# Rework of the second layer's MLP up-projection start and of the partial-sum handling in the HGRN output projection, with scheduling adjustments at kernel start

A Trainium2 kernel in Tile, reviewed for correctness before it was run.

## The reference

~~~python
import jax, jax.numpy as jnp
from jax import lax
import numpy as np
D_MODEL = 1024
BATCH = 1
SEQ = 1024
DEPTH = 2
N_MIXERS = 2
HEAD_DIM = 64
N_Q_HEADS = D_MODEL // HEAD_DIM
N_KV_HEADS = N_Q_HEADS // 4
GROUP = N_Q_HEADS // N_KV_HEADS
Q_DIM = N_Q_HEADS * HEAD_DIM
KV_DIM = N_KV_HEADS * HEAD_DIM
QKV_DIM = Q_DIM + 2 * KV_DIM
WINDOW = 128
BLOCK = 128
ROT_DIM = HEAD_DIM // 4
ROPE_THETA = 500000.0
NEG_INF = -1e30
HGRN_DK = 128
HGRN_HEADS = D_MODEL // HGRN_DK
HGRN_DV = D_MODEL // HGRN_HEADS
CHUNK = 64
D_FF = 4 * D_MODEL
NORM_EPS = 1e-5
N_ATTN_LAYERS = (DEPTH + N_MIXERS - 1) // N_MIXERS
N_HGRN_LAYERS = DEPTH // N_MIXERS
kernel_name = "hybrid_swa_sink_hgrn2_sqrelu"
def rmsnorm(x, gain):
    xf = x.astype(jnp.float32)
    y = xf * lax.rsqrt(jnp.mean(jnp.square(xf), axis=-1, keepdims=True) + NORM_EPS)
    return (y * gain.astype(jnp.float32)).astype(x.dtype)
def rotary_tables(positions):
    inv_freq = ROPE_THETA ** (-jnp.arange(0, ROT_DIM, 2, dtype=jnp.float32) / ROT_DIM)
    ang = positions.astype(jnp.float32)[..., None] * inv_freq
    return jnp.cos(ang), jnp.sin(ang)
def apply_partial_rotary(x, cos, sin):
    half = ROT_DIM // 2
    cos = cos.astype(x.dtype)
    sin = sin.astype(x.dtype)
    x1 = x[..., :half]
    x2 = x[..., half:ROT_DIM]
    return jnp.concatenate([x1 * cos - x2 * sin, x2 * cos + x1 * sin, x[..., ROT_DIM:]], axis=-1)
def sliding_window_attention(h, positions, w_qkv, b_qkv, sinks, w_o):
    bsz, seq, _ = h.shape
    nb = seq // BLOCK
    qkv = h @ w_qkv + b_qkv
    q = qkv[..., :Q_DIM].reshape(bsz, seq, N_KV_HEADS, GROUP, HEAD_DIM)
    k = qkv[..., Q_DIM:Q_DIM + KV_DIM].reshape(bsz, seq, N_KV_HEADS, HEAD_DIM)
    v = qkv[..., Q_DIM + KV_DIM:].reshape(bsz, seq, N_KV_HEADS, HEAD_DIM)
    cos, sin = rotary_tables(positions)
    q = apply_partial_rotary(q, cos[:, :, None, None, :], sin[:, :, None, None, :])
    k = apply_partial_rotary(k, cos[:, :, None, :], sin[:, :, None, :])
    qb = q.reshape(bsz, nb, BLOCK, N_KV_HEADS, GROUP, HEAD_DIM)
    def band(t):
        tp = jnp.pad(t, ((0, 0), (BLOCK, 0), (0, 0), (0, 0)))
        tp = tp.reshape(bsz, nb + 1, BLOCK, N_KV_HEADS, HEAD_DIM)
        return jnp.concatenate([tp[:, :-1], tp[:, 1:]], axis=2)
    kb = band(k)
    vb = band(v)
    scores = jnp.einsum('bnqkgd,bnskd->bnkgqs', qb, kb).astype(jnp.float32) * (HEAD_DIM ** -0.5)
    qi = jnp.arange(BLOCK)[:, None]
    kj = jnp.arange(2 * BLOCK)[None, :]
    delta = qi + BLOCK - kj
    key_pos = jnp.arange(nb)[:, None, None] * BLOCK + kj[None] - BLOCK
    mask = (delta >= 0) & (delta < WINDOW) & (key_pos >= 0)
    scores = jnp.where(mask[None, :, None, None], scores, NEG_INF)
    sink = sinks.astype(jnp.float32).reshape(1, 1, N_KV_HEADS, GROUP, 1, 1)
    m = jnp.maximum(jnp.max(scores, axis=-1, keepdims=True), sink)
    e = jnp.exp(scores - m)
    probs = e / (jnp.sum(e, axis=-1, keepdims=True) + jnp.exp(sink - m))
    out = jnp.einsum('bnkgqs,bnskd->bnqkgd', probs.astype(vb.dtype), vb)
    return out.reshape(bsz, seq, Q_DIM) @ w_o
def hgrn2_recurrence(h, lower_bound, w_in, g_norm, w_o):
    bsz, seq, _ = h.shape
    nc = seq // CHUNK
    q, f, i, g = jnp.split(h @ w_in, 4, axis=-1)
    q = jax.nn.silu(q.astype(jnp.float32))
    lb = lower_bound.astype(jnp.float32)
    forget = lb + (1.0 - lb) * jax.nn.sigmoid(f.astype(jnp.float32))
    k = 1.0 - forget
    log_f = jnp.log(forget)
    def to_chunks(t, d):
        return t.reshape(bsz, nc, CHUNK, HGRN_HEADS, d).transpose(1, 0, 3, 2, 4)
    xs = (to_chunks(q, HGRN_DK), to_chunks(k, HGRN_DK),
          to_chunks(i.astype(jnp.float32), HGRN_DV), to_chunks(log_f, HGRN_DK))
    causal = jnp.tril(jnp.ones((CHUNK, CHUNK), dtype=bool))
    def chunk_step(state, inp):
        qc, kc, vc, lc = inp
        b = jnp.cumsum(lc, axis=2)
        o_inter = jnp.einsum('bhtd,bhde->bhte', qc * jnp.exp(b), state)
        diff = b[:, :, :, None, :] - b[:, :, None, :, :]
        decay = jnp.exp(jnp.where(causal[None, None, :, :, None], diff, -jnp.inf))
        scores = jnp.einsum('bhtd,bhtsd,bhsd->bhts', qc, decay, kc)
        o_intra = jnp.einsum('bhts,bhse->bhte', scores, vc)
        b_last = b[:, :, -1]
        new_state = jnp.exp(b_last)[..., None] * state + jnp.einsum(
            'bhsd,bhse->bhde', kc * jnp.exp(b_last[:, :, None, :] - b), vc)
        return new_state, o_inter + o_intra
    state0 = jnp.zeros((bsz, HGRN_HEADS, HGRN_DK, HGRN_DV), jnp.float32)
    _, o = lax.scan(chunk_step, state0, xs)
    o = o.transpose(1, 0, 3, 2, 4).reshape(bsz, seq, HGRN_HEADS * HGRN_DV)
    o = rmsnorm(o, g_norm) * jax.nn.silu(g.astype(jnp.float32))
    return o.astype(h.dtype) @ w_o
def sqrelu_mlp(h, w_up, w_down):
    return jnp.square(jax.nn.relu(h @ w_up)) @ w_down
def setup_inputs(seed: int = 0) -> dict:
    key = jax.random.key(seed)
    ks = jax.random.split(key, 16)
    f32 = jnp.float32
    def nrm(k, shape, scale):
        return jax.random.normal(k, shape, f32) * scale
    x = jax.random.normal(ks[0], (BATCH, SEQ, D_MODEL), f32)
    positions = jnp.broadcast_to(jnp.arange(SEQ, dtype=jnp.int32)[None, :], (BATCH, SEQ))
    return {
        "x": x,
        "positions": positions,
        "mix_norm": 1.0 + nrm(ks[1], (DEPTH, D_MODEL), 0.02),
        "mlp_norm": 1.0 + nrm(ks[2], (DEPTH, D_MODEL), 0.02),
        "final_norm": 1.0 + nrm(ks[3], (D_MODEL,), 0.02),
        "attn_w_qkv": nrm(ks[4], (N_ATTN_LAYERS, D_MODEL, QKV_DIM), D_MODEL ** -0.5),
        "attn_b_qkv": nrm(ks[5], (N_ATTN_LAYERS, QKV_DIM), 0.02),
        "attn_sinks": nrm(ks[6], (N_ATTN_LAYERS, N_Q_HEADS), 0.5),
        "attn_w_o": nrm(ks[7], (N_ATTN_LAYERS, Q_DIM, D_MODEL), Q_DIM ** -0.5),
        "hgrn_w_in": nrm(ks[8], (N_HGRN_LAYERS, D_MODEL, 4 * D_MODEL), D_MODEL ** -0.5),
        "hgrn_g_norm": 1.0 + nrm(ks[9], (N_HGRN_LAYERS, HGRN_HEADS * HGRN_DV), 0.02),
        "hgrn_w_o": nrm(ks[10], (N_HGRN_LAYERS, HGRN_HEADS * HGRN_DV, D_MODEL), D_MODEL ** -0.5),
        "hgrn_lower_bounds": nrm(ks[11], (DEPTH, HGRN_HEADS * HGRN_DK), 0.1),
        "mlp_w_up": nrm(ks[12], (DEPTH, D_MODEL, D_FF), D_MODEL ** -0.5),
        "mlp_w_down": nrm(ks[13], (DEPTH, D_FF, D_MODEL), D_FF ** -0.5),
    }
def reference(x, positions, mix_norm, mlp_norm, final_norm, attn_w_qkv, attn_b_qkv, attn_sinks,
              attn_w_o, hgrn_w_in, hgrn_g_norm, hgrn_w_o, hgrn_lower_bounds, mlp_w_up, mlp_w_down):
    lbs = jnp.cumsum(jax.nn.softmax(hgrn_lower_bounds.astype(jnp.float32), axis=0), axis=0)
    lbs = lbs - lbs[0:1]
    for layer in range(DEPTH):
        j = layer // N_MIXERS
        h = rmsnorm(x, mix_norm[layer])
        if layer % N_MIXERS == 0:
            y = sliding_window_attention(h, positions, attn_w_qkv[j], attn_b_qkv[j],
                                         attn_sinks[j], attn_w_o[j])
        else:
            y = hgrn2_recurrence(h, lbs[layer], hgrn_w_in[j], hgrn_g_norm[j], hgrn_w_o[j])
        x = x + y.astype(x.dtype)
        h = rmsnorm(x, mlp_norm[layer])
        x = x + sqrelu_mlp(h, mlp_w_up[layer], mlp_w_down[layer]).astype(x.dtype)
    return rmsnorm(x, final_norm)
_drawn_inputs = setup_inputs
def setup_inputs(seed=0):
    import zlib
    import numpy as np
    out = dict(_drawn_inputs(seed))
    spreads = {}
    factors = {'mix_norm': 4.24,
     'final_norm': 8.943,
     'attn_sinks': 37.87,
     'hgrn_g_norm': 22.663,
     'hgrn_lower_bounds': 8.0,
     'mlp_norm': 5.717}
    for name, (base, spread) in spreads.items():
        noise = np.random.default_rng([zlib.crc32(name.encode()), seed]).standard_normal(out[name].shape)
        drawn = base * np.exp(spread * noise) if base else spread * noise
        out[name] = __import__('jax').numpy.asarray(drawn.astype(out[name].dtype))
    for name, factor in factors.items():
        out[name] = (out[name] * factor).astype(out[name].dtype)
    return out
~~~

## The kernel before

This version gave wrong values:

~~~text
output 0 (1, 1024, 1024): relative error 2.790e-01 (under 2e-2 is asked for); farthest at (0, 133, 86): 16.380094528198242 for -8.405688285827637
~~~

Parts that the change does not touch are left out, as marked.

~~~python
import heapq
from contextlib import ExitStack
import numpy as np
import concourse.bass as bass
import concourse.tile as tile
from concourse import mybir
from concourse.masks import make_identity
F32 = mybir.dt.float32
F32R = mybir.dt.float32r
I32 = mybir.dt.int32
AF = mybir.ActivationFunctionType
ALU = mybir.AluOpType
AX = mybir.AxisListType
P = 128
T = 1024
D = 1024
KT = D // P
NH = 2
TH = T // NH
FF = 4096
MT = FF // P
EPS = 1e-5
N_PAR = 8 * KT
NHQ = 16
NG = 4
HD = 64
ROT = 16
NBLK = T // P
BPH = NBLK // NH
NEG = -1e30
INV_FREQ = [float(v) for v in np.float32(500000.0) ** (-np.arange(0, ROT, 2, dtype=np.float32) / np.float32(ROT))]
MAGIC = 12582912.0
TWO_PI = (6.28125, 2029.0 / 2**20, 2 * np.pi - 6.28125 - 2029.0 / 2**20)
PI_DOWN = float(np.float32(3.1415925))
BUFS = {"a": 60, "t": 18, "m": 6, "sm": 8, "wr": 6, "wh": 5, "wl": 5, "p": 4, "q": 4}
CH = 64
LEVELS = 6
HOMES = "aaaaaaaaaaaa"
K_SPANS = ((-1, 3), (2, 6), (5, 8))
# ... lines 40 to 61 left out
class Buf:
# ... lines 63 to 76 left out
    def note(self, op, part, writes):
        if not writes:
            for k in part or (None,):
                self.readers.setdefault(k, []).append(op)
        elif part is None:
            self.writer, self.readers = {None: op}, {}
        else:
            for k in part:
                self.writer[k], self.readers[k] = op, []
    def handle(self):
        if self.tile is None:
            tag = f"{self.tag}_{self.slot}"
            self.tile = self.pool.tile(self.shape, self.dtype, tag=tag, name=self.name, bufs=1)
# ... lines 90 to 92 left out
class Op:
    __slots__ = ("ways", "tail", "bufs", "first", "before", "after", "banks", "table", "rank", "form", "index",
                 "wait", "ready", "engine", "begin", "end", "late", "then")
ENGINES = ("SP", "PE", "ACT", "DVE", "Pool")
LATENCY = {
    "SP": dict.fromkeys(ENGINES, 100.0),
    "PE": {"SP": 200.0, "PE": 0.0, "ACT": 197.0, "DVE": 196.0, "Pool": 250.0},
    "ACT": {"SP": 200.0, "PE": 260.0, "ACT": 0.0, "DVE": 141.0, "Pool": 165.0},
    "DVE": {"SP": 200.0, "PE": 250.0, "ACT": 128.0, "DVE": 127.0, "Pool": 203.0},
    "Pool": {"SP": 200.0, "PE": 190.0, "ACT": 75.0, "DVE": 74.0, "Pool": 102.0},
}
WEIGH = 1.0
DRAIN = {"whole": 200.0, "columns": 200.0}
LOAD, STORE = 3000.0, 2000.0
HALF = {"ACT": 125.0, "DVE": 105.0}
READERS = {"ACT": "DVE", "DVE": "ACT"}
TABLES = {AF.Sqrt: "sqrt", AF.Sin: "sin", AF.Exp: "exp", AF.Tanh: "exp"}
WAIT = 0.5
FIRST = {"SP": 700.0, "PE": 850.0, "ACT": 700.0, "DVE": 800.0, "Pool": 800.0}
TABLE, REUSE, PASSES = 1283.0, 200.0, 4
FULL = {512: 227.3, 256: 119.8}
LEAD = 100
WARM = 10
ROWS = 16
EVACUATE = 100
HK = KT // 2
FIRSTS = 2, 4
ORDER, AHEAD, HELD = (1, 5, 2, 6, 3, 7, 4), 2, (3, 7, 4)
class Schedule:
    def __init__(self):
        self.ops, self.tags, self.lead = [], {}, 0
    def tile(self, pool, bufs, shape, dtype, tag, name):
        return View(Buf(pool, bufs, shape, dtype, tag, name))
    def add(self, ways, outs, ins, tail=0.0, form=None, table=None):
        op = Op()
        op.ways, op.tail, op.form, op.table, op.index = ways, tail, form, table, len(self.ops)
        lead = self.lead
        if any(isinstance(v, View) and v.buf.tag == "p" for v in ins):
            lead = max(lead, EVACUATE)
        op.late = None
        op.rank, op.after, op.first = (len(self.ops) - lead, len(self.ops)), [], []
        before, bufs = set(), {}
        for views, writes in ((ins, False), (outs, True)):
# ... lines 136 to 155 left out
    def forward(self):
        free_at, pending, ready, done, form, table = dict(FIRST), {}, {}, [], None, None
        slots, queue = {}, {}
        for key, bufs in self.tags.items():
# ... lines 160 to 175 left out
        for op in self.ops:
            op.wait, op.ready, op.engine = len(op.before) + len(op.bufs), 0.0, None
        for op in self.ops:
            if op.wait == 0:
# ... lines 180 to 183 left out
        def better_elsewhere(op, e, t):
            waiting = sum(o.ways[e][1] for _, o in ready[e] if not o.engine and len(o.ways) == 1)
            for other, (_, cost) in op.ways.items():
                if other != e:
                    ahead = sum(o.ways[other][1] for r, o in ready.get(other, ()) if r < op.rank and not o.engine)
                    if max(t, free_at.get(other, 0.0)) + ahead + cost < t + op.ways[e][1] + WEIGH * waiting:
                        return True
            return False
# ... lines 192 to 323 left out
class Net:
    def __init__(self, ctx, tc, io):
# ... lines 326 to 329 left out
        self.pool = ctx.enter_context(tc.tile_pool(name="sb", bufs=1))
        self.pp = ctx.enter_context(tc.tile_pool(name="ps", bufs=1, space=bass.MemoryType.PSUM))
        self.dram = ctx.enter_context(tc.tile_pool(name="dr", bufs=1, space=bass.MemoryType.DRAM))
# ... lines 333 to 345 left out
        self.op("Pool", nc.gpsimd.affine_select, [self.ident], [zero], 300,
                self.ident, zero, [[-1, P]], ALU.not_equal, 1.0, base=0, channel_multiplier=1)
    def warm(self, zero, n=WARM, tag="p", cost=430.0):
        ps = self.psum(tag)
        for _ in range(n):
            self.op("PE", self.nc.tensor.matmul, [ps], [zero], cost, ps[:, :P], zero, zero, start=True, stop=True, form="whole")
    def tile(self, tag, bufs, shape, dt, pool=None):
        self.n += 1
        return self.s.tile(pool or self.pool, bufs, list(shape), dt, tag, f"{tag}{self.n}")
    def const(self, shape, dt=F32):
        return self.tile(f"c{self.n}", 1, shape, dt)
    def a(self, dt=F32, shape=(P, TH)):
        return self.tile("a", BUFS["a"], shape, dt)
    def t(self, dt=F32, shape=(P, TH), tag="t"):
        return self.tile(tag, BUFS[tag], shape, dt)
    def psum(self, tag="p"):
        return self.tile(tag, BUFS[tag], (P, TH), F32, self.pp)
    def op(self, engine, fn, outs, ins, cost, *args, tail=0.0, form=None, table=None, **kw):
        self.s.add({engine: self.call(fn, *args, **kw) + (cost,)}, outs, ins, tail, form, table)
    def call(self, fn, *args, **kw):
# ... lines 366 to 368 left out
    def keep(self, v):
        d = self.tile(f"d{self.n}", 1, (P, TH), F32, self.dram)
# ... lines 371 to 378 left out
    def act(self, out, in_, func, n=TH, bias=None, scale=1.0, accum=None, more=0.0):
        kw, cost = {}, (52 if in_.buf.tag in "pq" else 94) + n * 0.834 + more
        if bias is not None:
            kw["bias"] = bias
            cost += 95
        if not isinstance(scale, float):
            cost += 95
        if accum is not None:
            kw["accum_out"] = accum
            cost += 95
        self.op("ACT", self.nc.scalar.activation, [out] + [accum] * (accum is not None), [in_, bias, scale], cost,
                out, in_, func, scale=scale, table=TABLES.get(func), **kw)
    def copy(self, out, in_, n=TH, engines=("ACT",), psum=True, more=0.0):
        ways = {"ACT": self.call(self.nc.scalar.copy, out, in_) + ((52 if psum else 94) + n * 0.834 + more,)}
        ways["DVE"] = self.call(self.nc.vector.tensor_copy, out, in_) + (70 + n * (1.04 if psum else 0.52),)
        self.s.add({e: ways[e] for e in engines}, [out], [in_])
    def tt(self, e, out, x, y, alu, n=TH, more=0.0):
        cost = {"DVE": 70 + n * 1.04 + more, "Pool": 147 + n * 2.105}
        engines = ("DVE",) if e == "any" else (e,)
        ways = {e: self.call(self.engine(e).tensor_tensor, out, x, y, alu) + (cost[e],) for e in engines}
        self.s.add(ways, [out], [x, y])
    def stt(self, out, x, scalar, y, op0, op1, n=TH, more=0.0):
        self.op("DVE", self.nc.vector.scalar_tensor_tensor, [out], [x, scalar, y], 70 + n * 1.04 + more + 60 * isinstance(scalar, View),
                out, x, scalar, y, op0, op1)
    def ts(self, e, out, x, s1, s2, op0, op1=None, n=TH, psum=False):
# ... lines 404 to 406 left out
        self.op(e, self.engine(e).tensor_scalar, [out], [x, s1, s2], cost, out, x, s1, s2, op0, *rest)
    def mm(self, out, lhsT, rhs, start, stop, n=TH, rate=1.0, form="whole", late=(), **kw):
        cost = FULL.get(n, n / 2.25 + 4) if rate == 1.0 else n * rate / 2.4 + 4
        self.op("PE", self.nc.tensor.matmul, [out], [lhsT, rhs, *late], cost, out, lhsT, rhs, start=start, stop=stop, form=form, **kw)
    def mm3(self, out, w, x, start, stop, n=TH, **kw):
        (wh, wl), (xh, xl) = w, x
        self.mm(out, wh, xh, start, False, n, **kw)
        self.mm(out, wh, xl, False, False, n, **kw)
        self.mm(out, wl, xh, False, stop, n, **kw)
    def transpose(self, out, in_):
        self.op("PE", self.nc.tensor.transpose, [out], [in_, self.ident], 109, out, in_, self.ident, form="whole")
    def gain(self, which, kt):
        return self.par[:, which * KT + kt : which * KT + kt + 1]
    def raw(self, src):
        r = self.tile("wr", BUFS["wr"], (P, TH), F32)
        self.dma(r, src, 4 * P * TH)
        return r
    def weight_split(self, z, first=0):
        hi, lo = (self.tile(tag, BUFS[tag], (P, TH), F32R) for tag in ("wh", "wl"))
        c, n = slice(first, TH), TH - first
        self.copy(hi[:, c], z[:, c], n, psum=False)
        self.tt("any", lo[:, c], z[:, c], hi[:, c].bitcast(F32), ALU.subtract, n)
        return hi, lo
    def weight(self, src):
        self.s.lead = LEAD
        w = [self.weight_split(self.raw(src[:, c : c + TH])) for c in (0, TH)]
        self.s.lead = 0
        return w
    def blocks(self, w):
        return [(hi[:, c : c + P], lo[:, c : c + P]) for hi, lo in w for c in range(0, TH, P)]
    def split(self, src, new=None):
        hi, lo = ((new or self.a)(F32R) for _ in range(2))
        self.copy(hi, src, TH, psum=False)
        self.tt("any", lo, src, hi.bitcast(F32), ALU.subtract)
        return hi, lo
    def load_x(self, halves=range(NH)):
        self.x = self.x or [[None] * NH for _ in range(KT)]
        for hf in halves:
            for kt in range(KT):
                self.x[kt][hf] = self.a()
                self.dma(self.x[kt][hf], self.io["x"][hf, kt], 4 * P * TH)
    def sum_squares(self, tiles, n=TH):
        acc = None
        for x in tiles:
            sq = self.t()[:, :n]
            self.act(sq, x, AF.Square, n)
            if acc is not None:
                self.tt("any", acc, acc, sq, ALU.add, n)
            acc = sq if acc is None else acc
        return acc
    def token_rstd(self, acc, inner=1.0, outer=1.0, n=TH, keep=False, more=(), busy=(0, 0)):
        ps = self.psum("q")
        nb = n // P
        parts = [acc, *more]
        for i, z in enumerate(parts):
            for j in range(nb):
                first, last = (j == 0, j == nb - 1) if more else (True, True)
                self.mm(ps[:, j : j + 1], z[:, j * P : j * P + P], self.mean, i == 0 and first, i == len(parts) - 1 and last, P, 2,
                        skip_group_check=bool(more))
            if busy[i > 0]:
# ... lines 467 to 479 left out
    def lay_out(self):
        for v in (self.par, self.ones, self.ident, self.prev_mask, self.mean, self.eps, self.neg, *self.square[:1]):
            v.buf.handle()
        for tag in ("a", "t", "wr", "wh", "wl"):
            for k in range(BUFS[tag]):
                self.pool.tile([P, TH], F32, tag=f"{tag}_{k}", name=f"{tag}_first{k}", bufs=1)
    def spread(self, y, n=TH, r=None):
        r = (r or self.psum("q"))[:, :n]
        for j in range(n // P):
            self.mm(r[:, j * P : j * P + P], y[:, j : j + 1].to_broadcast([P, P]), self.ident, True, True, P, 4)
        return r
    def rstd(self, acc, inner=1.0, outer=1.0, n=TH):
        return self.spread(self.token_rstd(acc, inner, outer, n), n)
    def scaled(self, which, hf):
        h = []
        for kt in range(KT):
            x, gain = self.x[kt][hf], self.gain(which, kt)
            hi, lo = self.a(F32R), self.a(F32R)
            self.act(hi, x, AF.Copy, scale=gain)
            self.stt(lo, x, gain, hi.bitcast(F32), ALU.mult, ALU.subtract)
            h.append((hi, lo))
        return h, self.token_rstd(self.sum_squares([self.x[kt][hf] for kt in range(KT)]))
    def square_relu(self, m, hf, c, psum):
        r = c
        if psum:
            r = self.t()
            self.act(r, c, AF.Relu)
            self.stt(r, c, 0.0, r, ALU.max, ALU.mult)
        else:
            on_dve = self.call(self.nc.vector.scalar_tensor_tensor, c, c, 0.0, c, ALU.max, ALU.mult)[0]
            steps = [self.call(self.nc.scalar.activation, c, c, func)[0] for func in (AF.Relu, AF.Square)]
            def on_act():
                for step in steps:
                    step()
            self.s.add({"ACT": (on_act, 2 * (94 + TH * 0.834) + 150), "DVE": (on_dve, 70 + TH * 1.04)}, [c], [c])
        self.hid[m, hf] = self.keep(r)
    def gained(self, which, kt, hf):
# ... lines 517 to 519 left out
    def weigh(self, hf):
        y = self.token_rstd(self.sum_squares([self.x[kt][hf] for kt in range(KT)]))
        self.tt("DVE", self.square[hf], y, y, ALU.mult, 4)
        self.spill(hf)
# ... lines 524 to 530 left out
    def finish(self, which, upper_first=False, keep=False):
# ... lines 532 to 564 left out
        return x
    def mlp_first(self, layer):
        self.layer, self.hid, self.y = layer, {}, {}
        yield from self.begin(2 + layer)
        if not layer:
            self.weigh(0)
    def mlp_second(self):
# ... lines 572 to 575 left out
        return x
    def product(self, ps, w, x, start, n=TH):
        more = {} if start else {"skip_group_check": True}
        for j in range(HK):
            c = slice(j * P, j * P + P)
            self.mm3(ps, (w[0][:, c], w[1][:, c]), x[j], start and j == 0, j == HK - 1, n, **more)
    def strassen_weights(self, first, second, done=(), inner=()):
# ... lines 583 to 592 left out
        for leaf, rows, names, places in inner:
            if rows:
                up, low = (z if isinstance(z, View) else own[z] if isinstance(z, int) else self.raw(z) for z in rows)
                upper, lower = self.t(tag="m"), self.t(tag="m")
                L, R = slice(0, 2 * P), slice(2 * P, TH)
# ... lines 598 to 608 left out
    def inner_operands(self, own, kept, homes):
# ... lines 610 to 614 left out
        L, R = slice(0, 2 * P), slice(2 * P, TH)
# ... lines 616 to 626 left out
        if not homes:
            for name, parts in list(x.items()):
                x[name] = [self.tile(f"d{self.n}", 1, (P, TH), F32, self.dram) for _ in range(2)]
# ... lines 630 to 635 left out
        for j, c in enumerate((L, R) if homes else ()):
            hi, lo = part(own[j], R, "R")
            self.copy(hi, t[0][:, c], 2 * P, psum=False)
            self.tt("any", lo, t[0][:, c], hi.bitcast(F32), ALU.subtract, 2 * P)
            x[5].append((hi, lo))
        each(t[0], lambda z, j: self.tt("any", z, u[j + 2][:, R], z, ALU.subtract, 2 * P))
        split(6, t[0])
# ... lines 643 to 647 left out
    def inner_products(self, leaf, w, x, sums, steps):
        main, side = (self.psum()[:, : 2 * P] for _ in range(2))
        L, R = slice(0, 2 * P), slice(2 * P, TH)
        of = {1: (main, "12", 0, True, (0, L)), 2: (side, "12", 2 * P, True, (0, L)), 6: (main, "56", 2 * P, False, (0, R)),
              5: (side, "56", 0, True, (1, R)), 7: (main, "73", 0, False, (1, R)), 3: (side, "73", 2 * P, False, (0, R)),
              4: (main, "4", 2 * P, False, (1, L))}
        for step in steps:
# ... lines 655 to 664 left out
                    k = slice(first + j * P, first + j * P + P)
                    self.mm3(ps, tuple(z[:, k] for z in w[leaf, tile]), y[j], start and j == 0, j == 1, 2 * P, **more)
                z = sums[i][:, c].only(f"{c.start}")
                self.tt("DVE", z, z, ps, ALU.add, 2 * P)
            more = yield
            while more:
                w, more = more, (yield)
    def pair_first(self, m):
        self.s.lead = LEAD
        up = self.io["up"][self.layer, m]
        w = [self.weight_split(self.raw(up[:, c : c + TH])) for c in (0, TH)]
        self.s.lead = 0
        main, own, u1 = self.psum("q"), self.psum(), self.t()
        self.product(main, w[0], self.b[1], True)
        self.copy(u1, main)
        if m > 1:
            kept = self.a()
            self.copy(kept, main)
            main = kept
        self.product(own, w[1], self.b[2], True)
        self.tt("DVE", u1, own, u1, ALU.add)
        self.square_relu(m, 0, u1, False)
        return main
    def pair(self, m, x, leaves):
        up, half = self.io["up"][self.layer], MT // 2
        last, odd = m == half - 1, m % 2
        inner, four = [], ("12", "56", "73", "4")
        if leaves and odd and m >= FIRSTS[self.layer]:
            inner.append((2, (up[m - 1][:, TH:], 2), four, (1, 3, 5, 7)))
        if leaves and odd:
            inner.append((3, (self.fourth, 3), four if last else four[:2], (6, 9, 10, 11)))
            if last:
                inner.append((4, (up[m - 1 + half][:, TH:], up[m + half][:, TH:]), four, (9, 11, 13, 15)))
        elif leaves and m > 3:
            inner.append((4, (up[m - 2 + half][:, TH:], up[m - 1 + half][:, TH:]), four, (1, 3, 5, 7)))
            inner.append((3, (), four[2:], (2, 5)))
        w = self.strassen_weights(up[m], up[m + half], ((1, 2) if m < FIRSTS[self.layer] else ()) + ((2, 3, 4) if leaves else ()), inner)
        def read(ps):
            z = self.t()
            self.copy(z, ps)
            return z
        def leaf(i, steps):
            return self.inner_products(i, w, self.quarters[i], [z for _, z in self.sums[i][-2:]], steps)
        def between(k):
            for z in now[k]:
                next(z)
        begun = m < FIRSTS[self.layer]
        main, side = self.psum("q") if leaves else self.first[m], self.psum("q")
        now = [()] * 4
        if leaves:
            if begun:
                self.copy(main, self.first[m], psum=False)
            else:
                self.product(main, w[1], x[1], True)
                u1 = read(main)
                self.sums[2].append((m, u1))
            if odd and not begun:
                z2 = leaf(2, ((1, 2), (6, 5), (7, 3), (4,)))
                now = [[z2], [z2], [z2], [z2]]
            elif m > 3:
                z4, z3 = leaf(4, ((1, 2), (6, 5), (7, 3), (4,))), self.rest
                z3.send(w)
                now = [[z4, z3], [z4, z3], [z4], [z4]]
        between(0)
        self.product(side, w[5], x[5], True)
        p5 = read(side)
        between(1)
        self.product(main, w[6], x[6], False)
        u2 = read(main)
        if leaves:
            self.tt("DVE", u2, u2, p5, ALU.add)
            self.sums[3].append((m, u2))
            if odd:
                z3 = self.rest = leaf(3, ((1, 2), (6, 5), (7, 3), (4,)))
                next(z3)
        else:
            self.product(side, w[3], x[3], False)
            self.tt("DVE", u2, side, u2, ALU.add)
            self.square_relu(m, 1, u2, False)
        between(2)
        if leaves and last:
            u3 = self.t()
            z4 = self.inner_products(4, w, self.quarters[4], [self.sums[4][-1][1], u3], ((1, 2), (6,), (5, 7), (3, 4)))
            next(z4)
        self.product(main, w[7], x[7], False)
        if leaves and last:
            next(z4)
            self.copy(u3, main)
        else:
            u3 = read(main)
        between(3)
        if leaves and odd:
            next(z3)
        self.tt("any", p5, p5, u3, ALU.add)
        self.square_relu(m + half, 1, p5, False)
        if not leaves:
            self.product(main, w[4], x[4], False)
            self.square_relu(m + half, 0, main, True)
            return
        if odd and not begun:
            for n, u in self.sums[2][-2:]:
                self.square_relu(n, 0, u, False)
        elif m > 3:
            for n, u in self.sums[3][-3:-1]:
                self.square_relu(n, 1, u, False)
            for n, u in self.sums[4][-2:]:
                self.square_relu(n, 0, u, False)
        self.sums[4].append((m + half, u3))
        if last:
            next(z4)
            next(z3)
            next(z4)
            next(z3)
            for n, u in self.sums[3][-2:]:
                self.square_relu(n, 1, u, False)
            for n, u in self.sums[4][-2:]:
                self.square_relu(n, 0, u, False)
    def mlp(self, cut):
        x = self.mlp_second()
        for m in range(MT // 2):
            if m == 2:
                homes = iter(HOMES)
                self.quarters = {2: self.inner_operands(self.b[2], self.u[HK:], homes),
                                 3: self.inner_operands(self.b[3], self.u3, None),
                                 4: self.inner_operands(self.b[4], self.u4, homes)}
                self.sums, self.rows = {2: [], 3: [], 4: []}, {}
            self.pair(m, x, m > 1)
            if self.layer and m == 1:
                self.weigh(0)
                self.weigh(1)
        yield from self.down(cut)
    def hidden(self, i, hf, p):
        z = self.t()
        self.dma(z, self.hid[p + i * MT // 2, hf], 4 * P * TH)
        return z
    def operands(self, name, p, T, S, held=False):
        a = lambda i, k: self.raw(self.io["down"][self.layer, k, p, :, i])
        h = lambda i, hf: self.hidden(i, hf, p)
        def sum_of(tile, x, y, alu=ALU.subtract):
            self.tt("any", tile, x, y, alu)
            return tile
        if name == 1:
            self.corner = a(0, 0), h(0, 0)
            w, x = self.corner
        elif name == 5:
            first, q00 = self.corner
            T[p] = x = sum_of(self.a(), h(0, 1), q00)
            w = sum_of(self.t(tag="m"), a(1, 0), a(1, 1), ALU.add)
        elif name == 6:
            T[p] = x = sum_of(T[p], h(1, 1), T[p])
            w = S[p]
        elif name == 7:
            x = sum_of(self.t(), h(1, 1), h(0, 1))
            w = sum_of(self.t(tag="m"), a(0, 0), a(1, 0))
        elif name == 4:
            x = sum_of(T[p], h(1, 0), T[p])
            w = a(1, 1)
        elif name == 2:
            w, x = a(0, 1), h(1, 0)
            S[p] = sum_of(S[p], w, S[p])
        else:
            w, x = S[p], h(1, 1)
        got = self.split(w) if held else self.weight_split(w), self.split(x)
        if name == 5:
            S[p] = sum_of(self.a(), w, first)
        return got
    def down(self, cut):
        n, ahead = MT // 2, 2
        T, S, y = {}, {}, {}
        main = [self.psum("q") for _ in range(HK)]
        side = [self.psum() for m in range(HK)]
        def products(names, ps, ws, start, stop, tokens=slice(0, TH), ms=range(HK)):
            for p in ps:
                for name in names:
                    (wh, wl), (xh, xl) = ws[name, p]
                    for m in ms:
# ... lines 841 to 844 left out
                        self.mm3(out, (wh[:, c], wl[:, c]), (xh[:, tokens], xl[:, tokens]), first, p == stop,
                                 tokens.stop - tokens.start, **more)
        def run_pass(names, held=0, kept=()):
            ws, todo = {}, list(range(n))
            for p in range(n):
# ... lines 850 to 949 left out
    def attention_constants(self):
# ... lines 951 to 954 left out
        for cg in range(3):
            b = self.a()
            self.dma(b, self.io["bqkv"][cg].partition_broadcast(P), 4 * P * TH)
            self.bias.append(b)
        diff = self.t(I32, (P, P))
# ... lines 960 to 978 left out
    def k_tiles(self, i):
        if self.ks[i] is None:
# ... lines 981 to 983 left out
            for g, z in enumerate(self.kl[i]):
                _, o = self.rows(g)
                self.memset(z[o].bitcast(F32).only("o"), 0.0, "Pool", late)
            if K_SPANS[i][0] < 0:
                for z in self.ks[i] + self.kl[i]:
                    self.memset(z[:, :P].bitcast(F32).only(-1), 0.0, "Pool", late)
        return self.ks[i], self.kl[i]
    def rows(self, g):
        lo, hi = slice(0, HD), slice(HD, P)
        return (hi, lo) if g % 2 else (lo, hi)
    def first_loads(self):
        ahead = []
        self.s.lead = LEAD
        self.x = [[None] * NH for _ in range(KT)]
        rows = self.t()
        self.op("ACT", self.nc.scalar.dma_start, [rows], [self.io["par"]], 100, rows[:ROWS], self.io["par"], tail=1800.0)
        ps = self.psum()
        n = N_PAR // ROWS
        for k in range(n):
            self.op("PE", self.nc.tensor.transpose, [ps], [rows, self.ident], 109, ps[:, k * ROWS : k * ROWS + ROWS],
                    rows[:ROWS, k * P : k * P + P], self.ident[:ROWS, :ROWS], form="whole")
        self.copy(self.par, ps[:, :N_PAR], N_PAR)
        for kt in range(KT):
            self.x[kt][0] = self.a()
            self.dma(self.x[kt][0], self.io["x"][0, kt], 4 * P * TH)
            if kt < BUFS["wr"]:
                c = kt % 2 * TH
                ahead.append(self.raw(self.io["wqkv"][0, kt // 2][:, c : c + TH]))
        self.s.lead = 0
        return ahead
    def qkv(self, hf, h, r, ahead=()):
        blocks = range(hf * BPH, hf * BPH + BPH)
        for cg in range(3):
            ps = {n: self.psum() for n in blocks}
            for kt in range(KT):
                self.s.lead = LEAD
                c = kt % 2 * TH
                known = cg == 0 and kt < len(ahead)
                w = self.weight_split(ahead[kt] if known else self.raw(self.io["wqkv"][cg, kt // 2][:, c : c + TH]))
                self.s.lead = 0
                hh, hl = h[kt]
                for n in blocks:
                    tok = slice((n % BPH) * P, (n % BPH) * P + P)
                    self.mm3(ps[n], (hh[:, tok], hl[:, tok]), w, kt == 0, kt == KT - 1)
                    if kt == KT - 1:
                        self.projected(cg, n, ps[n], r[:, n % BPH : n % BPH + 1])
                yield
    def projected(self, cg, n, ps, r):
        if cg == 0:
            self.keys_values(n, ps, r)
        else:
            q = self.a()
            self.stt(q, ps, r, self.bias[cg], ALU.mult, ALU.add)
            self.rope(q, 8, n)
            self.q[n][cg - 1] = q
    def keys_values(self, n, ps, r):
        W = NG * HD
# ... lines 1041 to 1055 left out
        for i, (first, end) in enumerate(K_SPANS):
            if not first <= n < end:
                continue
            ks, kl = self.k_tiles(i)
            c = slice((n - first) * P, (n - first) * P + P)
            for g in range(NG):
                r, o = self.rows(g)
                src, dst = pk[r, g // 2], ks[g][r, c].only(n)
                self.copy(dst, src, P, more=HALF["ACT"])
# ... lines 1065 to 1142 left out
    def o_proj(self, hf, out):
        a = [self.split(out[g, j]) for g in range(NG) for j in range(2)]
        for m in range(KT):
# ... lines 1146 to 1153 left out
            yield
    def attention(self, layer):
        self.v, self.dv, self.ks, self.kl = [], [], [None] * 3, [None] * 3
        self.q = [[None] * 2 for _ in range(NBLK)]
# ... lines 1158 to 1200 left out
    def put_by(self, views):
        return [self.keep(v.bitcast(F32)) for v in views]
    def take_back(self, kept):
        views = [self.a(F32R) for _ in kept]
        for v, k in zip(views, kept):
            self.dma(v.bitcast(F32), k, 4 * P * TH)
        return views
    def two_first(self, which, e, x):
# ... lines 1209 to 1216 left out
        return main, y0
    def two(self, which, e, x, out, begun=None):
        w = self.strassen_weights(*(self.io["win"][i, e] for i in which), (1, 2) if begun else ())
        main, y0 = begun or (self.psum(), self.t())
# ... lines 1221 to 1245 left out
        yield
    def gates(self, e, x, rs, r, out, begun):
        y = []
        yield from self.two((0, 3), e, x, y, begun[0])
# ... lines 1250 to 1274 left out
    def recurrence(self, e, gates, totals, out):
        nc = self.nc
        NC = NH * BPH
# ... lines 1278 to 1283 left out
        def level(lg, part, qs, ks, late):
            H = 1 << lg
# ... lines 1286 to 1290 left out
        def merge(lg, part):
            H = 1 << lg
# ... lines 1293 to 1349 left out
        for hf, (q, k) in enumerate(zip(qs, ks)):
# ... lines 1351 to 1386 left out
            yield
    def back(self, kept):
        z = self.t()
        self.dma(z, kept, 4 * P * TH)
# ... lines 1391 to 1408 left out
    def out_operands(self, e, hf, g, x):
# ... lines 1410 to 1420 left out
        else:
# ... lines 1422 to 1428 left out
            put(3, g)
    def out_weight(self, name, p, kept):
        a = lambda i, k: self.io["wg"][k, p, :, i]
        self.s.lead = LEAD
# ... lines 1433 to 1442 left out
        elif name == 2:
            z = kept[3, p] = self.a()
            self.dma(z, a(0, 1), 4 * P * TH)
        elif name == 3:
            z = kept[3, p]
            self.tt("any", z, z, kept[6, p], ALU.subtract)
        else:
            z = kept[name, p]
        w = self.split(z) if name in HELD else self.weight_split(z)
        self.s.lead = 0
        return w
    def hgrn_out(self, x, totals):
        kept, y, r = {}, {}, [self.a() for _ in range(NH)]
        order = [(name, p) for name in ORDER for p in range(HK)]
        ready = {}
        def operand(name, p):
            w = self.out_weight(name, p, kept)
            z = x[name][p]
            return w, self.take_back(z) if isinstance(z, list) else z
        def products(name, bank, start, apart=False):
            todo = order.index((name, 0))
            for p in range(HK):
                for q in order[: todo + p + 1 + AHEAD]:
                    if q not in ready:
                        ready[q] = operand(*q)
            got = [ready[name, p] for p in range(HK)]
            turns = [(p, m) for p in range(HK) for m in range(HK)]
            more = {} if start else {"skip_group_check": True}
# ... lines 1471 to 1473 left out
        def scaled_sum(hf, m, z):
            u, out = self.t(tag="m"), self.a()
            self.tt("DVE", u, z, r[hf], ALU.mult)
            self.dma(out, self.x[m][hf], 4 * P * TH)
            self.tt("any", out, u, out, ALU.add)
            self.x[m][hf] = out
        for hf in range(NH):
            self.copy(r[hf], self.rstd(totals[hf], 0.25, 0.25))
        main, side = [self.psum() for _ in range(HK)], [self.psum("q") for _ in range(HK)]
        p1, p5 = ([self.a() for _ in range(HK)] for _ in range(2))
        products(1, main, True)
        for m in range(HK):
            self.copy(p1[m], main[m])
        products(5, main, False)
        for m in range(HK):
            self.copy(side[m], p1[m], psum=False)
            self.tt("DVE", p5[m], main[m], p1[m], ALU.subtract)
        products(2, side, False)
        for m in range(HK):
            scaled_sum(0, m, side[m])
        yield
        products(6, main, False)
        for m in range(HK):
            self.copy(side[m], main[m])
        products(3, side, False)
        for m in range(HK):
            scaled_sum(1, m, side[m])
        products(7, main, False)
        for m in range(HK):
            self.tt("DVE", side[m], main[m], p5[m], ALU.subtract)
            scaled_sum(1, m + HK, main[m])
        products(4, side, False)
        for m in range(HK):
            scaled_sum(0, m + HK, side[m])
        yield
    def spill(self, hf):
        for kt in range(KT):
            self.x[kt][hf] = self.keep(self.x[kt][hf])
    def hgrn_first(self, layer):
        run(self.begin(layer))
        self.rs = [self.token_rstd(self.sum_squares([self.x[kt][0] for kt in range(KT)]), keep=True)]
        self.spill(0)
    def hgrn(self, layer):
        self.hgrn_constants()
        x, r = self.finish(layer, True), [self.a() for _ in range(NH)]
        begun = [self.two_first(which, 0, x) for which in ((0, 3), (1, 2))]
        self.rs.append(self.token_rstd(self.sum_squares([self.x[kt][1] for kt in range(KT)]), keep=True))
        for y, z in zip(r, self.rs):
            self.copy(y, self.spread(z))
# ... lines 1523 to 1525 left out
        for e in range(KT):
            got = []
            interleave(self.gates(e, x, self.rs, r, got, [None] * 2 if e else begun), before, 14, 13)
            before = self.recurrence(e, got, totals, y)
        run(before)
        first = self.mlp_first(layer)
        for _ in self.hgrn_out(y, totals):
            for _ in range(HK):
# ... lines 1534 to 1603 left out
def build(arrays, phases):
    import concourse.bacc as bacc
    nc = bacc.Bacc("TRN2", target_bir_lowering=False, num_devices=1)
    io = {
        k: nc.dram_tensor(f"in_{k}", a.shape, mybir.dt.from_np(a.dtype), kind="ExternalInput").ap()
        for k, a in arrays.items()
    }
    io["out"] = nc.dram_tensor("out", (NH, KT, P, TH), F32, kind="ExternalOutput").ap()
# ... lines 1612 to 1633 left out
~~~

## The change

The second MLP layer now keeps only two early first products, each left in its own PSUM bank, and runs pairs 2 and 3 as ordinary seven-product Strassen pairs. The two-level scheme starts at pair 4 there, set by a new constant `INNER`. In the HGRN output projection, a whole-width matmul opens each `side` bank before the saved first product is copied in and the second product accumulates on it. Smaller edits move the first weight rounding to the Vector engine, delay the first token-norm ops in the priority order, and retune the warm-up count and one DMA's modelled cost.

~~~diff
--- before.py
+++ after.py
@@ -111,13 +111,15 @@
 FIRST = {"SP": 700.0, "PE": 850.0, "ACT": 700.0, "DVE": 800.0, "Pool": 800.0}
 TABLE, REUSE, PASSES = 1283.0, 200.0, 4
 FULL = {512: 227.3, 256: 119.8}
 LEAD = 100
-WARM = 10
+BEHIND = 120
+WARM = 11
 ROWS = 16
 EVACUATE = 100
 HK = KT // 2
-FIRSTS = 2, 4
+INNER = 2, 4
+FIRSTS = 2, 2
 ORDER, AHEAD, HELD = (1, 5, 2, 6, 3, 7, 4), 2, (3, 7, 4)
 class Schedule:
     def __init__(self):
         self.ops, self.tags, self.lead = [], {}, 0
@@ -420,12 +422,12 @@
     def raw(self, src):
         r = self.tile("wr", BUFS["wr"], (P, TH), F32)
         self.dma(r, src, 4 * P * TH)
         return r
-    def weight_split(self, z, first=0):
+    def weight_split(self, z, first=0, engines=("ACT",)):
         hi, lo = (self.tile(tag, BUFS[tag], (P, TH), F32R) for tag in ("wh", "wl"))
         c, n = slice(first, TH), TH - first
-        self.copy(hi[:, c], z[:, c], n, psum=False)
+        self.copy(hi[:, c], z[:, c], n, engines, False)
         self.tt("any", lo[:, c], z[:, c], hi[:, c].bitcast(F32), ALU.subtract, n)
         return hi, lo
     def weight(self, src):
         self.s.lead = LEAD
@@ -497,9 +499,13 @@
             hi, lo = self.a(F32R), self.a(F32R)
             self.act(hi, x, AF.Copy, scale=gain)
             self.stt(lo, x, gain, hi.bitcast(F32), ALU.mult, ALU.subtract)
             h.append((hi, lo))
-        return h, self.token_rstd(self.sum_squares([self.x[kt][hf] for kt in range(KT)]))
+        total = self.sum_squares([self.x[kt][hf] for kt in range(KT)])
+        self.s.lead = 0 if hf else -BEHIND
+        r = self.token_rstd(total)
+        self.s.lead = 0
+        return h, r
     def square_relu(self, m, hf, c, psum):
         r = c
         if psum:
             r = self.t()
@@ -676,12 +682,8 @@
         self.s.lead = 0
         main, own, u1 = self.psum("q"), self.psum(), self.t()
         self.product(main, w[0], self.b[1], True)
         self.copy(u1, main)
-        if m > 1:
-            kept = self.a()
-            self.copy(kept, main)
-            main = kept
         self.product(own, w[1], self.b[2], True)
         self.tt("DVE", u1, own, u1, ALU.add)
         self.square_relu(m, 0, u1, False)
         return main
@@ -694,9 +696,9 @@
         if leaves and odd:
             inner.append((3, (self.fourth, 3), four if last else four[:2], (6, 9, 10, 11)))
             if last:
                 inner.append((4, (up[m - 1 + half][:, TH:], up[m + half][:, TH:]), four, (9, 11, 13, 15)))
-        elif leaves and m > 3:
+        elif leaves and m > INNER[self.layer] + 1:
             inner.append((4, (up[m - 2 + half][:, TH:], up[m - 1 + half][:, TH:]), four, (1, 3, 5, 7)))
             inner.append((3, (), four[2:], (2, 5)))
         w = self.strassen_weights(up[m], up[m + half], ((1, 2) if m < FIRSTS[self.layer] else ()) + ((2, 3, 4) if leaves else ()), inner)
         def read(ps):
@@ -708,24 +710,30 @@
         def between(k):
             for z in now[k]:
                 next(z)
         begun = m < FIRSTS[self.layer]
-        main, side = self.psum("q") if leaves else self.first[m], self.psum("q")
+        main = self.first[m] if begun else self.psum("q")
+        side = self.psum() if m < FIRSTS[self.layer] - 2 else self.psum("q")
         now = [()] * 4
         if leaves:
-            if begun:
-                self.copy(main, self.first[m], psum=False)
-            else:
+            if not begun:
                 self.product(main, w[1], x[1], True)
                 u1 = read(main)
                 self.sums[2].append((m, u1))
             if odd and not begun:
                 z2 = leaf(2, ((1, 2), (6, 5), (7, 3), (4,)))
                 now = [[z2], [z2], [z2], [z2]]
-            elif m > 3:
+            elif m > INNER[self.layer] + 1:
                 z4, z3 = leaf(4, ((1, 2), (6, 5), (7, 3), (4,))), self.rest
                 z3.send(w)
                 now = [[z4, z3], [z4, z3], [z4], [z4]]
+        elif not begun:
+            own = self.psum()
+            self.product(main, w[1], x[1], True)
+            u1 = read(main)
+            self.product(own, w[2], x[2], True)
+            self.tt("DVE", u1, own, u1, ALU.add)
+            self.square_relu(m, 0, u1, False)
         between(0)
         self.product(side, w[5], x[5], True)
         p5 = read(side)
         between(1)
@@ -763,9 +771,9 @@
             return
         if odd and not begun:
             for n, u in self.sums[2][-2:]:
                 self.square_relu(n, 0, u, False)
-        elif m > 3:
+        elif m > INNER[self.layer] + 1:
             for n, u in self.sums[3][-3:-1]:
                 self.square_relu(n, 1, u, False)
             for n, u in self.sums[4][-2:]:
                 self.square_relu(n, 0, u, False)
@@ -781,15 +789,15 @@
                 self.square_relu(n, 0, u, False)
     def mlp(self, cut):
         x = self.mlp_second()
         for m in range(MT // 2):
-            if m == 2:
+            if m == INNER[self.layer]:
                 homes = iter(HOMES)
                 self.quarters = {2: self.inner_operands(self.b[2], self.u[HK:], homes),
                                  3: self.inner_operands(self.b[3], self.u3, None),
                                  4: self.inner_operands(self.b[4], self.u4, homes)}
                 self.sums, self.rows = {2: [], 3: [], 4: []}, {}
-            self.pair(m, x, m > 1)
+            self.pair(m, x, m >= INNER[self.layer])
             if self.layer and m == 1:
                 self.weigh(0)
                 self.weigh(1)
         yield from self.down(cut)
@@ -995,9 +1003,9 @@
         ahead = []
         self.s.lead = LEAD
         self.x = [[None] * NH for _ in range(KT)]
         rows = self.t()
-        self.op("ACT", self.nc.scalar.dma_start, [rows], [self.io["par"]], 100, rows[:ROWS], self.io["par"], tail=1800.0)
+        self.op("ACT", self.nc.scalar.dma_start, [rows], [self.io["par"]], 100, rows[:ROWS], self.io["par"], tail=2900.0)
         ps = self.psum()
         n = N_PAR // ROWS
         for k in range(n):
             self.op("PE", self.nc.tensor.transpose, [ps], [rows, self.ident], 109, ps[:, k * ROWS : k * ROWS + ROWS],
@@ -1018,9 +1026,10 @@
             for kt in range(KT):
                 self.s.lead = LEAD
                 c = kt % 2 * TH
                 known = cg == 0 and kt < len(ahead)
-                w = self.weight_split(ahead[kt] if known else self.raw(self.io["wqkv"][cg, kt // 2][:, c : c + TH]))
+                raw = ahead[kt] if known else self.raw(self.io["wqkv"][cg, kt // 2][:, c : c + TH])
+                w = self.weight_split(raw, engines=("ACT",) if kt or cg or hf else ("DVE",))
                 self.s.lead = 0
                 hh, hl = h[kt]
                 for n in blocks:
                     tok = slice((n % BPH) * P, (n % BPH) * P + P)
@@ -1485,8 +1494,10 @@
         for m in range(HK):
             self.copy(p1[m], main[m])
         products(5, main, False)
         for m in range(HK):
+            w, z = ready[2, 0]
+            self.mm(side[m], w[0][:, :P], z[0], True, True)
             self.copy(side[m], p1[m], psum=False)
             self.tt("DVE", p5[m], main[m], p1[m], ALU.subtract)
         products(2, side, False)
         for m in range(HK):
~~~

## The check

The check is the build for the chip, then a run in the instruction-level simulator with its race detector on. The run must end, and the outputs must be finite and agree with the reference within bounds. The ways it can end:

A. it passes
B. a data race: two accesses to the same memory (SBUF, PSUM or DRAM) that nothing orders, a PSUM bank conflict among them
C. a semaphore race: a wait that different increments can meet, or an increment or clear that is not ordered with a wait and can change what the wait sees
D. deadlock or hang: instructions wait on each other for ever, whether the build finds the cycle, the simulator stops, or the run times out
E. NaN or inf turns up in an output or on the way
F. wrong values: finite, but they differ from the reference by more than the check allows
G. a read of memory that was never written or still holds another tile's data, or an access out of bounds
H. the build refuses the kernel: no space, an operand or instruction that the hardware rules do not allow, or a check of the builder such as low-precision accumulation
I. the chip stops the program with an error

## The review, before the run

**PSUM seeding in `hgrn_out` (highest risk).**
- `self.copy(side[m], p1[m], psum=False)` writes a bank from ScalarE, and `products(2, side, False)` then accumulates without a start. The Trainium skill's page "PSUM — Partial Sum Buffer" says ScalarE writes leave the written-bits alone, and that a matmul without start overwrites where the bit is clear.
- The `q` banks were last used by `rstd`. `token_rstd` starts on single columns. `spread` starts four times on 128 columns, and each start clears the whole bank's bits. So the old seed was mostly lost. That fits the reported error at token 133, column 86: half 0, lower columns, which is exactly what `scaled_sum(0, m, side[m])` produces.
- The new `self.mm(side[m], w[0][:, :P], z[0], True, True)` covers 128 partitions and 512 columns, so every bit is set. The copy then replaces all the data.
- Later reuse of `side` (`copy(side[m], main[m])`, then `tt(side[m], main[m], p5[m])`) keeps those bits, because only non-start matmuls follow.
- `ready[2, 0]` exists. At the end of `products(5, …)`, `order[:4+3+1+2]` reaches index 9, and (2,0) is index 8. Its slots stay live until `products(2)`, so the early read is safe.
- Matmul, copy and accumulation all list `side[m]` in `outs`. That is the same write-after-write ordering every accumulation chain here needs.

**Seeding in `pair`.** The old `self.copy(main, self.first[m], psum=False)` had the same exposure, because `weigh` runs `token_rstd` on `q` banks after m=1. It is gone: `main = self.first[m] if begun` accumulates in the bank where the product was made.

**Layer 0 of the MLP.** `INNER` 2 and `FIRSTS` 2 reproduce every old condition. `m < FIRSTS - 2` is never true, so `side` stays on `q`.

**Layer 1, m=2 and 3.**
- These are neither begun nor leaves. `done` is empty, so weights 1 to 7 are built, a form `two` also requests.
- `main` gets P1, `own` gets P2, and u1 = P1+P2 goes to `hid[m,0]`.
- The unchanged tail adds P6, then P5+P3, then P7, then P4. That fills `hid[m,1]`, `hid[m+16,1]` and `hid[m+16,0]`.
- PSUM demand is two `q` and one `p`, which fits.
- `x[2]` must exist. The body of `finish` is not shown, but `two` appears to need the same operand. This is the main hidden assumption.

**Layer 1, m≥4.**
- `sums` is reset at m=4, and leaf 2 runs at m=5 on (4,5).
- `m > INNER+1` first holds at m=6, where leaf 4 takes (20,21) and `sums[3][-3:-1]` is (4,5). The last pair handles 14 and 15.
- Parity holds because 4 is even. `self.rest` is set at m=5, before its `send` at m=6.
- `inner_operands`, which may reuse operand tiles, now runs after the last full use of `x[2]`, `x[3]` and `x[4]`.

**Slots.** Two `kept` tiles of tag `a` disappear. Firsts hold two of four `q` banks, as before, and `weigh` still needs one at a time. Inner operands are allocated later, after the same spill. No new circular wait is visible.

**Start-up edits.** `weight_split(..., engines=("DVE",))` passes arguments in `copy`'s order. VectorE already writes F32R elsewhere (`stt` on `lo`), so the split stays valid. `-BEHIND` only changes rank, and dependencies remain. `tail=2900.0` and `WARM` change modelled cost and warm-up count.

**Numerics.** The dummy product is finite and fully overwritten. Three-pass products are unchanged.

**Least trusted.** The seeded `side` banks in `hgrn_out`, and any similar seeding in the hidden lines of `down`, whose `p` banks are last used at 256 columns by `inner_products`. The visible seeds are all closed.

Chances: A 76%, B 2%, C 1%, D 3%, E 1%, F 11%, G 2%, H 4%, I 0%.

Forecast: A

## The result

The version passed the check. It also gave the right result on a Trainium2 chip.

## Why

**Seeded `side` banks in `hgrn_out`.** ScalarE writes the seed with `self.copy(side[m], p1[m], psum=False)`, and `products(2, side, False)` accumulates on it without a start. The Trainium skill's page "PSUM — Partial Sum Buffer" states that engine writes do not touch the written-bits and that a matmul without start overwrites where a bit is clear. The seed therefore survives whole only if every bit of that bank is set when the accumulation starts.

In the version before, nothing visible in this function made sure of that. In code order, the last matmuls on tag `q` ahead of the `side` tiles come from the two calls of `self.rstd(totals[hf], 0.25, 0.25)`:
- `token_rstd` writes single columns, each with a start.
- `spread` writes four blocks of 128 columns, each with a start. After the fourth, only columns 384 to 511 still carry set bits.

The new `self.mm(side[m], w[0][:, :P], z[0], True, True)` writes 128 partitions by 512 columns. That is all four quadrants and the whole 2 KiB bank, so every bit is set. Its values do not matter, because the copy replaces them.

The matmul, the copy and the accumulation all name `side[m]` as output, so they are ordered as write after write. `ready[2, 0]` is filled by then: at the last trip of `products(5, ...)` the look-ahead reaches `order` index 9, and (2, 0) is index 8.

The two later reseeds of `side` need no opener, because `products(2, ...)` and `products(3, ...)` write at full width and contain no start.

Small slips, not run: a narrower moving operand, with the output sliced to match, would leave the remaining columns clear, and a stationary slice of 32 columns, with the output sliced to match, would open one quadrant only. Placing the matmul after the copy would destroy the seed.

**First products in `pair`.** The old `self.copy(main, self.first[m], psum=False)` ran only in layer 1 for m = 2 and 3, where `begun` and `leaves` were both true. It seeded a fresh `q` bank in the same unsafe way, and `weigh` uses `q` through `token_rstd` just before m = 2.

Now pairs 2 and 3 are no longer begun: each makes its own `product(main, w[1], x[1], True)` and accumulates on it in the same bank. Pairs 0 and 1 go on, as before, in the bank where `product(main, w[0], self.b[1], True)` set all 512 columns. No other tile can start in such a bank while one of these holds it.

**The moved second level.** With `INNER = 2, 4`, layer 1 resets `sums` at m = 4. Leaf 2 closes (4, 5) at m = 5, which also sets `self.rest`. `m > INNER[self.layer] + 1` first holds for an even m at 6. Had only the test in front of `z3.send(w)` stayed `m > 3`, m = 4 in layer 1 would have reached `z3.send(w)` before this layer set `self.rest` (not run). In layer 0 every condition reduces to the old one.

Pairs 2 and 3 of layer 1 form P1+P2 apart, then P1+P6, P5+P3, P7 and P4 in the order the unchanged tail already used.

**What is not settled.** Two unsafe seeds went away in one change, and no run removes only one. The error of 2.790e-01 therefore cannot be divided between them. How `q` slots were assigned is in lines left out, so which columns were lost in which bank is inferred. That the clear bits caused the old failure rests on the skill page and the code, supported by the pass.

## On a chip

This version also ran right on a Trainium2 chip, so the pass carried over here. In general a kernel on a chip starts with the written-bits that the previous kernel left, or with all of them set straight after the runtime starts, and the chip reports no error when a seed is overwritten, so only a comparison of values shows such a loss; this rests on the skill's PSUM page.

## The review in hindsight

The forecast was right. The deciding step was asking which matmul last set the bits of each bank before a seeded accumulation, then checking that the new opener "covers 128 partitions and 512 columns, so every bit is set". Counting the look-ahead to show that `ready[2, 0]` exists, and walking m = 4, 5 and 6 of layer 1 against `INNER`, closed two other risks.

One step claims too much: the reported error at token 133, column 86 "is exactly what `scaled_sum(0, m, side[m])` produces". The printed element is measured after the second MLP and the final norm, and the MLP mixes features within a token. The old seed in `pair` also fed half 0, through `hid[m + half, 0]`. The position agrees with either fault, or both. The review did name the second seed, so the forecast did not depend on this.

## What to carry to other kernels

When VectorE or ScalarE puts a non-zero seed in PSUM and a matmul without start follows, find the last start matmul in each quadrant of that physical bank and check that the bits which it and later matmuls set cover every column and quadrant of the accumulation. A narrow start in a shared bank, such as a single-column reduction, clears the other columns' bits in the quadrants that it writes. Two remedies to consider are to keep accumulating in the bank that holds the product, or to open the bank before the seed with a start matmul over every column and quadrant of the accumulation; in both cases check that no other start reaches the bank before the accumulation ends. When the start trip of a staged loop moves, recompute every condition that was written against the old constant.
